# Mix phase: ScalarE and VectorE program order for the output-projection evacuation and the per-head normalised write, prompt loop

A Trainium2 kernel in raw Bass, reviewed for correctness before it was run.

## The reference

~~~python
import math
import jax, jax.numpy as jnp
from jax import lax
import numpy as np
D_MODEL = 1024
BATCH = 1
SEQ = 2048
DEPTH = 1
DEC_BATCH = 1
DEC_SEQ = 32
PAST_LEN = 4096
CHUNK = 64
Q_BLOCK = 128
D_MIX = D_MODEL
RET_HEADS = 4
RET_DK = D_MIX // 2 // RET_HEADS
RET_DV = RET_DK
RET_WIDTH = RET_HEADS * RET_DV
DIFF_HEADS = 4
DIFF_DV = (D_MIX - RET_WIDTH) // DIFF_HEADS
DIFF_DK = DIFF_DV // 2
DIFF_WIDTH = DIFF_HEADS * DIFF_DV
IN_WIDTHS = (RET_HEADS * RET_DK, RET_HEADS * RET_DK, RET_WIDTH, RET_WIDTH,
             2 * DIFF_HEADS * DIFF_DK, 2 * DIFF_HEADS * DIFF_DK, DIFF_WIDTH)
D_IN = sum(IN_WIDTHS)
D_FF = 4 * D_MODEL
ROPE_THETA = 10000.0
NORM_EPS = 1e-6
SUBLN_EPS = 1e-5
NEG_INF = -1e30
kernel_name = 'hybrid_retention_diffattn_stream_step'
def rms_normalize(x, eps):
    xf = x.astype(jnp.float32)
    return xf * lax.rsqrt(jnp.mean(xf * xf, axis=-1, keepdims=True) + eps)
def rmsnorm(x, w, eps=NORM_EPS):
    return (rms_normalize(x, eps) * w.astype(jnp.float32)).astype(x.dtype)
def rope(x, pos):
    d = x.shape[-1]
    inv = ROPE_THETA ** (-jnp.arange(0, d, 2, dtype=jnp.float32) / d)
    ang = pos.astype(jnp.float32)[:, None] * inv[None, :]
    cos = jnp.cos(ang)[None, :, None, :]
    sin = jnp.sin(ang)[None, :, None, :]
    xf = x.astype(jnp.float32)
    x1, x2 = xf[..., : d // 2], xf[..., d // 2:]
    return jnp.concatenate([x1 * cos - x2 * sin, x2 * cos + x1 * sin], axis=-1).astype(x.dtype)
def retention_log_gamma():
    return jnp.log1p(-(2.0 ** (-5.0 - jnp.arange(RET_HEADS, dtype=jnp.float32))))[:, None]
def retention_block(state, q, k, v):
    L = q.shape[2]
    lg = retention_log_gamma()
    idx = jnp.arange(L, dtype=jnp.float32)
    rel = idx[:, None] - idx[None, :]
    decay = jnp.where(rel >= 0, jnp.exp(lg[:, :, None] * jnp.maximum(rel, 0.0)), 0.0)
    scores = jnp.einsum('bhld,bhmd->bhlm', q, k) * decay
    o = jnp.einsum('bhlm,bhmv->bhlv', scores, v)
    o = o + jnp.einsum('bhld,bhdv->bhlv', q * jnp.exp(lg * (idx + 1.0))[:, :, None], state)
    new_state = jnp.exp(lg * L)[..., None] * state + jnp.einsum(
        'bhld,bhlv->bhdv', k * jnp.exp(lg * (L - 1.0 - idx))[:, :, None], v)
    return new_state, o
def retention_scan(state, q, k, v, block_len):
    B, L, H, _ = q.shape
    nc = L // block_len
    def to_blocks(t):
        return t.astype(jnp.float32).reshape(B, nc, block_len, H, t.shape[-1]).transpose(1, 0, 3, 2, 4)
    state, o = lax.scan(lambda s, xs: retention_block(s, *xs), state,
                        (to_blocks(q), to_blocks(k), to_blocks(v)))
    o = o.transpose(1, 0, 3, 2, 4).reshape(B, L, H, v.shape[-1])
    return o, state
def diff_attention_core(q, k, v, mask, lam, subln_w, lambda_init):
    B, Lq = q.shape[:2]
    Lk = k.shape[1]
    s = jnp.einsum('bqhd,bkhd->bhqk', q, k).astype(jnp.float32) * (DIFF_DK ** -0.5)
    s = jnp.where(mask[None, None], s, NEG_INF)
    p = jax.nn.softmax(s, axis=-1).reshape(B, DIFF_HEADS, 2, Lq, Lk)
    a = p[:, :, 0] - lam * p[:, :, 1]
    o = jnp.einsum('bhqk,bkhv->bqhv', a.astype(v.dtype), v)
    o = rms_normalize(o, SUBLN_EPS) * subln_w.astype(jnp.float32) * (1.0 - lambda_init)
    return o.astype(v.dtype)
def hybrid_layer(x, pos, ret_state, k_past, v_past, norm_mix_pre, norm_mix_post, w_in, diff_subln,
                 lambda_q1, lambda_k1, lambda_q2, lambda_k2, w_out, norm_ffn_pre, norm_ffn_post,
                 w_up, w_down, lambda_init):
    B, L, _ = x.shape
    h = rmsnorm(x, norm_mix_pre)
    z = h @ w_in
    cuts = np.cumsum(IN_WIDTHS)[:-1].tolist()
    rq, rk, rv, rg, dq, dk, dv = jnp.split(z, cuts, axis=-1)
    rq = rope(rq.reshape(B, L, RET_HEADS, RET_DK), pos)
    rk = rope(rk.reshape(B, L, RET_HEADS, RET_DK), pos) * (RET_DK ** -0.5)
    rv = rv.reshape(B, L, RET_HEADS, RET_DV)
    block_len = CHUNK if k_past is None else L
    ro, new_ret_state = retention_scan(ret_state.astype(jnp.float32), rq, rk, rv, block_len)
    ro = rms_normalize(ro, NORM_EPS).reshape(B, L, RET_WIDTH)
    ret_out = (jax.nn.silu(rg.astype(jnp.float32)) * ro).astype(x.dtype)
    dq = rope(dq.reshape(B, L, 2 * DIFF_HEADS, DIFF_DK), pos)
    dk = rope(dk.reshape(B, L, 2 * DIFF_HEADS, DIFF_DK), pos)
    dv = dv.reshape(B, L, DIFF_HEADS, DIFF_DV)
    lam = (jnp.exp(jnp.sum(lambda_q1.astype(jnp.float32) * lambda_k1.astype(jnp.float32)))
           - jnp.exp(jnp.sum(lambda_q2.astype(jnp.float32) * lambda_k2.astype(jnp.float32)))
           + lambda_init)
    if k_past is None:
        kpos = jnp.arange(L)
        def query_block(i):
            qb = lax.dynamic_slice_in_dim(dq, i * Q_BLOCK, Q_BLOCK, axis=1)
            qpos = i * Q_BLOCK + jnp.arange(Q_BLOCK)
            mask = kpos[None, :] < (qpos[:, None] // CHUNK + 1) * CHUNK
            return diff_attention_core(qb, dk, dv, mask, lam, diff_subln, lambda_init)
        do = lax.map(query_block, jnp.arange(L // Q_BLOCK))
        do = do.transpose(1, 0, 2, 3, 4).reshape(B, L, DIFF_HEADS, DIFF_DV)
    else:
        k_all = jnp.concatenate([k_past.astype(dk.dtype), dk], axis=1)
        v_all = jnp.concatenate([v_past.astype(dv.dtype), dv], axis=1)
        mask = jnp.ones((L, k_all.shape[1]), dtype=bool)
        do = diff_attention_core(dq, k_all, v_all, mask, lam, diff_subln, lambda_init)
    diff_out = do.reshape(B, L, DIFF_WIDTH)
    mix = jnp.concatenate([ret_out, diff_out], axis=-1) @ w_out
    x = x + rmsnorm(mix, norm_mix_post)
    u = rmsnorm(x, norm_ffn_pre) @ w_up
    f = jnp.square(jax.nn.relu(u)) @ w_down
    x = x + rmsnorm(f, norm_ffn_post)
    return x, dk, dv, new_ret_state
def setup_inputs(seed: int = 0) -> dict:
    key = jax.random.key(seed)
    ks = jax.random.split(key, 20)
    f32 = jnp.float32
    def gain(k, n):
        return 1.0 + 0.02 * jax.random.normal(k, (DEPTH, n), f32)
    return {
        'x_prompt': jax.random.normal(ks[0], (BATCH, SEQ, D_MODEL), f32),
        'x_sample': jax.random.normal(ks[1], (DEC_BATCH, DEC_SEQ, D_MODEL), f32),
        'cache_diff_k': jax.random.normal(ks[2], (DEPTH, DEC_BATCH, PAST_LEN, 2 * DIFF_HEADS, DIFF_DK), f32),
        'cache_diff_v': jax.random.normal(ks[3], (DEPTH, DEC_BATCH, PAST_LEN, DIFF_HEADS, DIFF_DV), f32),
        'state_ret': 0.5 * jax.random.normal(ks[4], (DEPTH, DEC_BATCH, RET_HEADS, RET_DK, RET_DV), f32),
        'norm_mix_pre': gain(ks[5], D_MODEL),
        'norm_mix_post': gain(ks[6], D_MODEL),
        'w_in': jax.random.normal(ks[7], (DEPTH, D_MODEL, D_IN), f32) * D_MODEL ** -0.5,
        'diff_subln': gain(ks[8], DIFF_DV),
        'lambda_q1': 0.1 * jax.random.normal(ks[9], (DEPTH, DIFF_DK), f32),
        'lambda_k1': 0.1 * jax.random.normal(ks[10], (DEPTH, DIFF_DK), f32),
        'lambda_q2': 0.1 * jax.random.normal(ks[11], (DEPTH, DIFF_DK), f32),
        'lambda_k2': 0.1 * jax.random.normal(ks[12], (DEPTH, DIFF_DK), f32),
        'w_out': jax.random.normal(ks[13], (DEPTH, D_MIX, D_MODEL), f32) * D_MIX ** -0.5,
        'norm_ffn_pre': gain(ks[14], D_MODEL),
        'norm_ffn_post': gain(ks[15], D_MODEL),
        'w_up': jax.random.normal(ks[16], (DEPTH, D_MODEL, D_FF), f32) * D_MODEL ** -0.5,
        'w_down': jax.random.normal(ks[17], (DEPTH, D_FF, D_MODEL), f32) * D_FF ** -0.5,
    }
def reference(x_prompt, x_sample, cache_diff_k, cache_diff_v, state_ret, norm_mix_pre, norm_mix_post,
              w_in, diff_subln, lambda_q1, lambda_k1, lambda_q2, lambda_k2, w_out, norm_ffn_pre,
              norm_ffn_post, w_up, w_down):
    Bp, Lp, _ = x_prompt.shape
    Ls = x_sample.shape[1]
    past = cache_diff_k.shape[2]
    pos_prompt = jnp.arange(Lp)
    pos_sample = past + jnp.arange(Ls)
    yp, ys = x_prompt, x_sample
    kp_l, vp_l, sp_l, ks_l, vs_l, ss_l = [], [], [], [], [], []
    for l in range(DEPTH):
        lambda_init = 0.8 - 0.6 * math.exp(-0.3 * l)
        weights = (norm_mix_pre[l], norm_mix_post[l], w_in[l], diff_subln[l], lambda_q1[l], lambda_k1[l],
                   lambda_q2[l], lambda_k2[l], w_out[l], norm_ffn_pre[l], norm_ffn_post[l], w_up[l], w_down[l])
        zero_state = jnp.zeros((Bp, RET_HEADS, RET_DK, RET_DV), jnp.float32)
        yp, kp, vp, sp = hybrid_layer(yp, pos_prompt, zero_state, None, None, *weights, lambda_init)
        ys, kss, vss, sss = hybrid_layer(ys, pos_sample, state_ret[l], cache_diff_k[l], cache_diff_v[l],
                                         *weights, lambda_init)
        kp_l.append(kp); vp_l.append(vp); sp_l.append(sp.astype(x_prompt.dtype))
        ks_l.append(kss); vs_l.append(vss); ss_l.append(sss.astype(state_ret.dtype))
    k_prompt = jnp.stack(kp_l)
    v_prompt = jnp.stack(vp_l)
    ret_state_prompt = jnp.stack(sp_l)
    k_sample = jnp.stack(ks_l)
    v_sample = jnp.stack(vs_l)
    ret_state_sample = jnp.stack(ss_l)
    return (yp, ys, k_prompt, v_prompt, ret_state_prompt, k_sample, v_sample, ret_state_sample)
_drawn_inputs = setup_inputs
def setup_inputs(seed=0):
    import zlib
    import numpy as np
    out = dict(_drawn_inputs(seed))
    spreads = {}
    factors = {'norm_mix_post': 3.687,
     'diff_subln': 4.524,
     'lambda_q1': 6.06,
     'lambda_k1': 8.0,
     'norm_ffn_pre': 13.34,
     'norm_ffn_post': 51.794,
     'lambda_q2': 8.0,
     'lambda_k2': 22.197}
    for name, (base, spread) in spreads.items():
        noise = np.random.default_rng([zlib.crc32(name.encode()), seed]).standard_normal(out[name].shape)
        drawn = base * np.exp(spread * noise) if base else spread * noise
        out[name] = __import__('jax').numpy.asarray(drawn.astype(out[name].dtype))
    for name, factor in factors.items():
        out[name] = (out[name] * factor).astype(out[name].dtype)
    return out
~~~

## The kernel before

This version passed the check below.

Parts that the change does not touch are left out, as marked.

~~~python
import concourse.bass as bass
from concourse import mybir
from contextlib import ExitStack, contextmanager
F32 = mybir.dt.float32
F32R = mybir.dt.float32r
BF16 = mybir.dt.bfloat16
ALU = mybir.AluOpType
ACT = mybir.ActivationFunctionType
AX = mybir.AxisListType
P = 128
CHUNK = 64
RET_HEADS = 4
DIFF_HEADS = 4
HD = 128
DK = 64
NORM_EPS = 1e-6
SUBLN_EPS = 1e-5
LAMBDA_INIT = 0.2
NEG = -1e30
N = 512
@contextmanager
def phase(nc):
# ... lines 23 to 29 left out
class Prep:
    def __init__(self, nc, ctx, tag, banks, d_model, slots, junk=None, in_place=False):
        def sb(name, shape, dt=F32):
            return ctx.enter_context(nc.sbuf_tensor(f"{tag}_{name}", shape, dt))
        def sem(name):
            return nc.alloc_semaphore(f"{tag}_{name}")
# ... lines 36 to 100 left out
class Weights:
    def __init__(self, nc, ctx, tag, chunks, kt, staged=True):
        def sb(name, shape, dt=F32):
            return ctx.enter_context(nc.sbuf_tensor(f"{tag}_{name}", shape, dt))
        def sem(name):
            return nc.alloc_semaphore(f"{tag}_{name}")
# ... lines 107 to 147 left out
def retention_phase(nc, banks, seq, dec, x_p, x_s, gain, w_in, rope_tab, ret_tab, ident_d, state_in,
# ... lines 149 to 151 left out
    with phase(nc) as ctx:
        def sb(name, shape, dt=F32):
            return ctx.enter_context(nc.sbuf_tensor(f"ret_{name}", shape, dt))
        def sem(name):
            return nc.alloc_semaphore(f"ret_{name}")
        Z, T, QT, KT, SC, O = banks[0:2], banks[2:4], banks[4], banks[5], banks[6], banks[7]
# ... lines 158 to 200 left out
        with nc.Block() as block:
# ... lines 202 to 292 left out
            def _(dve):
# ... lines 294 to 299 left out
                def body(t, n, u, dec_tile=False):
                    S = state[1 if dec_tile else 0]
# ... lines 302 to 346 left out
            def _(pe):
                pe.wait_ge(s_const, 64)
                pre.pe_transpose(pe, ident[:], 1)
                def body(t, n, u, dec_tile=False, first=False):
                    S = state[1 if dec_tile else 0]
# ... lines 352 to 389 left out
def diff_projection_phase(nc, banks, seq, dec, x_p, x_s, gain, w_in, rope_tab, ident_d, q_scratch,
                          k_p, v_p, k_s, v_s):
    nt = seq // P
    with phase(nc) as ctx:
        def sb(name, shape, dt=F32):
            return ctx.enter_context(nc.sbuf_tensor(f"dp_{name}", shape, dt))
        def sem(name):
            return nc.alloc_semaphore(f"dp_{name}")
        Z, T = banks[0:3], banks[3:5]
# ... lines 399 to 531 left out
def mix_phase(nc, banks, seq, past, dec, x_p, x_s, q_scratch, ret_scratch, k_p, v_p, k_s, v_s,
# ... lines 533 to 539 left out
    with phase(nc) as ctx:
        def sb(name, shape, dt=F32):
            return ctx.enter_context(nc.sbuf_tensor(f"mix_{name}", shape, dt))
        def sem(name):
            return nc.alloc_semaphore(f"mix_{name}")
        SP_, T, O, Y = banks[0:4], banks[4:6], banks[6], banks[7]
        wt = Weights(nc, ctx, "mixw", 2, 8, staged=False)
        KT = sb("KT", [P, 4, seq])
        V = sb("V", [P, nt, N])
        Sall = sb("S", [P, max(4 * seq, 2 * (past + dec), 8 * N)])
        S = [[Sall[:, (2 * b + m) * seq:(2 * b + m + 1) * seq] for m in range(2)] for b in range(2)]
        Sd = [Sall[:, g * (past + dec):(g + 1) * (past + dec)] for g in range(2)]
        wt.raw = [Sall[:, i * 4 * N:(i + 1) * 4 * N].rearrange("p (k n) -> p k n", k=4) for i in range(2)]
        AT = sb("AT", [P, nt, P])
# ... lines 554 to 564 left out
        nm = [sb(f"nm{b}", [P, 2]) for b in range(2)]
        l = [sb(f"l{b}", [P, 2]) for b in range(2)]
        rl = [sb(f"rl{b}", [P, 2]) for b in range(2)]
        r = [sb(f"r{b}", [P, 1]) for b in range(2)]
        so, mo, ro = sb("so", [P, 1]), sb("mo", [P, 1]), [sb(f"rstd_o{b}", [P, 1]) for b in range(2)]
        sy, my, ry = sb("sy", [P, 1]), sb("my", [P, 1]), sb("ry", [P, 1])
        s_const, s_lamc = sem("constants_loaded"), sem("lambda_steps")
        s_kq = [sem("kq_loaded0"), sem("kq_loaded1")]
        s_q = sem("q_loaded")
        s_vl = [sem(f"v_loaded{t}") for t in range(nt)]
        s_ret = sem("ret_loaded")
        s_x = sem("x_loaded")
        s_x1 = sem("x1_ready")
        s_stored = sem("x1_stored")
        s_ktr = sem("k_and_q_transposed")
        s_kqs = sem("kqT_sbuf")
        s_tfree = [sem("T0_free"), sem("T1_free")]
        s_qk = sem("scores_psum")
        s_sc = sem("scores_sbuf")
        s_nm = sem("neg_max")
        s_e = sem("exp")
        s_rl, s_r = sem("recip_sums"), sem("ratio")
        s_A = sem("combined")
        s_ATp, s_AT = sem("AT_psum"), sem("AT_sbuf")
        s_o = sem("o_psum")
        s_osc = sem("o_scaled")
        s_so, s_mo, s_ro = sem("o_sumsq"), sem("o_meansq"), sem("o_rstd")
        s_mix = sem("mix_head")
        s_mTp, s_mTh, s_mTl = sem("mixT_psum"), sem("mixT_hi"), sem("mixT_lo")
        s_yp, s_y = sem("y_psum"), sem("y_sbuf")
        s_sy, s_my, s_ry, s_yn = sem("y_sumsq"), sem("y_meansq"), sem("y_rstd"), sem("y_normed")
        s_lam2 = sem("lambda_second_sum")
        wv = w_out.rearrange("(k p) n -> k p n", p=P)
        kv = k_p.rearrange("(n p) h d -> n p (h d)", p=P)
        vv = v_p.rearrange("(n p) h d -> n p (h d)", p=P)
        qv = q_scratch.rearrange("(n p) c -> n p c", p=P)
        rv = ret_scratch.rearrange("(n p) c -> n p c", p=P)
        xv = x_p[0].rearrange("(n p) d -> n p d", p=P)
        x1v = x1_scratch.rearrange("(n p) d -> n p d", p=P)
        ckv = cache_k.rearrange("(n p) h d -> n p (h d)", p=P)
        cvv = cache_v.rearrange("(n p) h d -> n p (h d)", p=P)
        def width(t):
            return (t + 1) * P
        def chunks(t):
            return [(m, c, min(N, width(t) - c)) for c in range(0, width(t), N) for m in range(2)]
        qk_first, n_qk = [], 0
        for t, h in items:
            qk_first.append(n_qk)
            n_qk += len(chunks(t))
        def groups(t):
            return [range(g, min(g + 4, t + 1)) for g in range(0, t + 1, 4)]
        t_uses, order = {}, []
        def plan():
            order.append(("k", 0)), order.append(("q", 0))
            for n, (t, h) in enumerate(items):
                if h == 2 and t + 1 < nt:
                    order.append(("k", t + 1)), order.append(("q", t + 1))
                for g in range(len(groups(t))):
                    order.append(("A", n, g))
                if h == 0 and t:
                    order.append(("m", t - 1, 0)), order.append(("m", t - 1, 1))
            order.append(("m", nt - 1, 0)), order.append(("m", nt - 1, 1))
            for i, use in enumerate(order):
                t_uses[use] = i
        plan()
        def bank_of(use):
            return T[t_uses[use] % 2]
        def wait_free(eng, use):
            i = t_uses[use]
            if i >= 2:
                eng.wait_ge(s_tfree[i % 2], i // 2)
        def freed(use):
            return s_tfree[t_uses[use] % 2]
        at_before = []
        a = 0
        for t, h in items:
            at_before.append(a)
            a += len(groups(t))
        at_before.append(a)
        with nc.Block() as block:
            @block.sync
            def _(sp):
                def kqv(t):
                    if t >= 2:
                        sp.wait_ge(s_ktr, 2 * (t - 2) + 1)
                    sp.dma_start(kn[t % 2][:], kv[t]).then_inc(s_kq[t % 2], 16)
                    if t >= 1:
                        sp.wait_ge(s_ktr, 2 * t)
                    sp.dma_start(qn[:], qv[t]).then_inc(s_q, 16)
                    sp.dma_start(V[:, t, :], vv[t]).then_inc(s_vl[t], 16)
                def finish(t):
                    if t < 0:
                        return
                    sp.wait_ge(s_x1, t + 1)
                    sp.dma_start(x1v[t], xr[:]).then_inc(s_stored, 16)
                    sp.wait_ge(s_stored, 16 * (t + 1))
                sp.dma_start(ident[:], ident_d).then_inc(s_const, 16)
                kqv(0)
                for i, row in enumerate(lambdas):
                    sp.dma_start(lam[:, i, :], row.to_broadcast([P, DK])).then_inc(s_const, 16)
                sp.dma_start(subw[:], subln.to_broadcast([P, HD])).then_inc(s_const, 16)
                sp.dma_start(gain_b[:], gain.to_broadcast([P, 1024])).then_inc(s_const, 16)
                wt.load(sp, wv, 0)
                for t in range(nt):
                    if t + 1 < nt:
                        kqv(t + 1)
                    if t >= 1:
                        sp.wait_ge(s_mTp, t)
                    sp.dma_start(mix[:, 0:N], rv[t]).then_inc(s_ret, 16)
                    if t >= 1:
                        finish(t - 2)
                        sp.dma_start(xr[:], xv[t - 1]).then_inc(s_x, 16)
                finish(nt - 2)
                sp.dma_start(xr[:], xv[nt - 1]).then_inc(s_x, 16)
                finish(nt - 1)
            def rstd_y(pool, t):
                pool.wait_ge(s_my, t + 1)
                nc.gpsimd.tensor_tensor(out=ry[:], in0=my[:], in1=half[:], op=ALU.pow).then_inc(s_ry, 1)
            def residual(pool, t):
                pool.wait_ge(s_x, 16 * (t + 1))
                pool.wait_ge(s_yn, t + 1)
                nc.gpsimd.tensor_tensor(out=xr[:], in0=xr[:], in1=y[:], op=ALU.add).then_inc(s_x1, 1)
            @block.gpsimd
            def _(pool):
                nc.gpsimd.memset(half[:], -0.5).then_inc(s_lamc, 1)
                pool.wait_ge(s_lamc, 1)
                def rstd_o(n):
                    pool.wait_ge(s_mo, n + 1)
                    nc.gpsimd.tensor_tensor(out=ro[n % 2][:], in0=mo[:], in1=half[:], op=ALU.pow).then_inc(s_ro, 1)
                for n, (t, h) in enumerate(items):
                    rstd_o(n)
                    if h == 0 and t >= 2:
                        rstd_y(pool, t - 2)
                    if h == 1 and t >= 2:
                        residual(pool, t - 2)
                for t in (nt - 2, nt - 1):
                    rstd_y(pool, t)
                    residual(pool, t)
            def act_mix(act, t):
                act.wait_ge(s_mTp, t + 1)
                for b in range(2):
                    nc.scalar.activation(mTh[:, 4 * b:4 * b + 4, :], bank_of(("m", t, b))[:, :].rearrange(
                        "p (k n) -> p k n", k=4), ACT.Copy).then_inc(s_mTh, 1)
            def act_half(act, t, b):
                if t and b == 0:
                    act.wait_ge(s_x1, t)
                act.wait_ge(s_yp, 2 * t + 1 + b)
                nc.scalar.activation(y[:, b * N:(b + 1) * N], Y[:], ACT.Copy).then_inc(s_y, 1)
                if b == 0:
                    return
                act.wait_ge(s_y, 2 * t + 2)
                nc.scalar.activation(junk[:], y[:], ACT.Square, accum_out=sy[:]).then_inc(s_sy, 1)
                act.wait_ge(s_sy, t + 1)
                nc.scalar.activation(my[:], sy[:], ACT.Copy, scale=1.0 / 1024, bias=NORM_EPS).then_inc(s_my, 1)
            @block.scalar
            def _(act):
                act.wait_ge(s_lamc, 4)
                nc.scalar.activation(le[:], lam[:, 0, 0:2], ACT.Exp).then_inc(s_lamc, 1)
                wt.act_hi(act)
                def kq(t):
                    act.wait_ge(s_ktr, 2 * t + 1)
                    use = ("k", t)
                    nc.scalar.activation(KT[:, :, t * P:(t + 1) * P], bank_of(use)[:, :].rearrange(
                        "p (k n) -> p k n", k=4), ACT.Copy).then_inc(freed(use), 1)
                    act.wait_ge(s_ktr, 2 * t + 2)
                    use = ("q", t)
                    nc.scalar.activation(qTs[t % 2][:], bank_of(use)[:, :].rearrange("p (k n) -> p k n", k=4),
                                         ACT.Copy, scale=float(DK) ** -0.5).then_inc(freed(use), 1)
                def exps(n):
                    t, h = items[n]
                    act.wait_ge(s_nm, n + 1)
                    for m in range(2):
                        nc.scalar.activation(S[n % 2][m][:, 0:width(t)], S[n % 2][m][:, 0:width(t)], ACT.Exp,
                                             bias=nm[n % 2][:, m:m + 1],
                                             accum_out=l[n % 2][:, m:m + 1]).then_inc(s_e, 1)
                kq(0)
                exps(0)
                for n, (t, h) in enumerate(items):
                    if h == 2 and t + 1 < nt:
                        kq(t + 1)
                    for g, blocks in enumerate(groups(t)):
                        use = ("A", n, g)
                        act.wait_ge(s_ATp, at_before[n] + g + 1)
                        if n and g == 0:
                            act.wait_ge(s_o, n)
                        m = len(blocks)
                        nc.scalar.activation(AT[:, 4 * g:4 * g + m, :], bank_of(use)[:, 0:m * P].rearrange(
                            "p (k n) -> p k n", k=m), ACT.Copy).then_inc(freed(use), 1)
                    if n + 1 < ntot:
                        exps(n + 1)
                    act.wait_ge(s_osc, n + 1)
                    nc.scalar.activation(junk[:, 0:HD], osc[:], ACT.Square, accum_out=so[:]).then_inc(s_so, 1)
                    act.wait_ge(s_so, n + 1)
                    nc.scalar.activation(mo[:], so[:], ACT.Copy, scale=1.0 / HD, bias=SUBLN_EPS).then_inc(s_mo, 1)
                    if h == 0 and t >= 2:
                        act_half(act, t - 2, 1)
                    if h == 0 and t:
                        act_mix(act, t - 1)
                    if h == 2 and t:
                        act_half(act, t - 1, 0)
                act_half(act, nt - 2, 1)
                act_mix(act, nt - 1)
                act_half(act, nt - 1, 0)
                act_half(act, nt - 1, 1)
            def dve_mT_lo(dve, t):
                for b in range(2):
                    use = ("m", t, b)
                    dve.wait_ge(s_mTh, 2 * t + 1 + b)
                    if b == 0 and t:
                        dve.wait_ge(s_yp, 2 * t)
                    nc.vector.tensor_tensor(out=mTl[:, 4 * b:4 * b + 4, :], in0=bank_of(use)[:, :].rearrange(
                        "p (k n) -> p k n", k=4), in1=mTh[:, 4 * b:4 * b + 4, :].bitcast(F32),
                        op=ALU.subtract).then_inc(freed(use), 1)
            def dve_y(dve, t):
                dve.wait_ge(s_ry, t + 1)
                nc.vector.scalar_tensor_tensor(out=y[:], in0=y[:], scalar=ry[:], in1=gain_b[:], op0=ALU.mult,
                                               op1=ALU.mult).then_inc(s_yn, 1)
            @block.vector
            def _(dve):
                dve.wait_ge(s_const, 16 * 7)
                dve.wait_ge(s_lamc, 1)
                pair = lam[:, :, :].rearrange("p (a b) d -> p a b d", b=2)
                nc.vector.tensor_tensor(out=pair[:, :, 0, :], in0=pair[:, :, 0, :], in1=pair[:, :, 1, :],
                                        op=ALU.mult).then_inc(s_lamc, 1)
                nc.vector.tensor_scalar(subw[:], subw[:], 1.0 - LAMBDA_INIT, None, ALU.mult)
                dve.wait_ge(s_lamc, 2)
                nc.vector.tensor_reduce(out=nlam[:], in_=lam[:, 0, :], axis=AX.X, op=ALU.add).then_inc(s_lamc, 1)
                dve.wait_ge(s_lamc, 3)
                nc.vector.tensor_reduce(out=rl[0][:, 0:1], in_=lam[:, 2, :], axis=AX.X, op=ALU.add).then_inc(s_lam2, 1)
                dve.wait_ge(s_lam2, 1)
                nc.vector.tensor_copy(lam[:, 0, 0:1], nlam[:])
                nc.vector.tensor_copy(lam[:, 0, 1:2], rl[0][:, 0:1]).then_inc(s_lamc, 1)
                dve.wait_ge(s_lamc, 5)
                nc.vector.tensor_tensor(out=nlam[:], in0=le[:, 1:2], in1=le[:, 0:1], op=ALU.subtract)\
                    .then_inc(s_lamc, 1)
                dve.wait_ge(s_lamc, 6)
                nc.vector.tensor_scalar(nlam[:], nlam[:], -LAMBDA_INIT, None, ALU.add).then_inc(s_lamc, 1)
                dve.wait_ge(s_lamc, 7)
                wt.dve_lo(dve)
                dve.wait_ge(wt.s_lo, 4)
                def copies(n, blocks, first):
                    for i, (m, c, w) in enumerate(blocks):
                        t, h = items[n]
                        j = qk_first[n] + first + i
                        dve.wait_ge(s_qk, j + 1)
                        src, dst = SP_[j % 4], S[n % 2][m]
                        acc = mx[n % 2][:, m, c // N:c // N + 1]
                        if c + w < width(t):
                            last = nc.vector.tensor_scalar(dst[:, c:c + w], src[:, 0:w], 1.0, None, ALU.mult,
                                                           ALU.max, accum_out=acc)
                        else:
                            nc.vector.memset(dst[0:CHUNK, c + w - CHUNK:c + w], NEG)
                            nc.vector.tensor_scalar(dst[0:CHUNK, c:c + w - CHUNK], src[0:CHUNK, 0:w - CHUNK], 1.0,
                                                    None, ALU.mult, ALU.max, accum_out=acc[0:CHUNK])
                            last = nc.vector.tensor_scalar(dst[CHUNK:P, c:c + w], src[CHUNK:P, 0:w], 1.0,
                                                           None, ALU.mult, ALU.max, accum_out=acc[CHUNK:P])
                        last.then_inc(s_sc, 1)
                def negmax(n):
                    t, h = items[n]
                    nch = len(chunks(t)) // 2
                    dve.wait_ge(s_sc, qk_first[n] + 2 * nch)
                    nc.vector.tensor_reduce(out=nm[n % 2][:], in_=mx[n % 2][:, :, 0:nch], axis=AX.X, op=ALU.max,
                                            negate=True).then_inc(s_nm, 1)
                def combine(n):
                    t, h = items[n]
                    b, w = n % 2, width(t)
                    dve.wait_ge(s_e, 2 * n + 2)
                    nc.vector.reciprocal(rl[b][:], l[b][:]).then_inc(s_rl, 1)
                    dve.wait_ge(s_rl, n + 1)
                    nc.vector.scalar_tensor_tensor(out=r[b][:], in0=l[b][:, 0:1], scalar=rl[b][:, 1:2],
                                                   in1=nlam[:], op0=ALU.mult, op1=ALU.mult).then_inc(s_r, 1)
                    dve.wait_ge(s_r, n + 1)
                    for c in range(0, w, N):
                        cols = slice(c, min(c + N, w))
                        nc.vector.scalar_tensor_tensor(out=S[b][0][:, cols], in0=S[b][1][:, cols], scalar=r[b][:],
                                                       in1=S[b][0][:, cols], op0=ALU.mult,
                                                       op1=ALU.add).then_inc(s_A, 1)
                def mix_head(n):
                    t, h = items[n]
                    if h == 0 and t:
                        dve.wait_ge(s_mTp, t)
                    dve.wait_ge(s_ro, n + 1)
                    nc.vector.scalar_tensor_tensor(out=mix[:, N + h * HD:N + (h + 1) * HD], in0=osc[:],
                                                   scalar=ro[n % 2][:], in1=subw[:], op0=ALU.mult,
                                                   op1=ALU.mult).then_inc(s_mix, 1)
                copies(0, chunks(0), 0)
                negmax(0)
                for n, (t, h) in enumerate(items):
                    blocks = chunks(items[n + 1][0]) if n + 1 < ntot else []
                    if n >= 1:
                        mix_head(n - 1)
                        dve.wait_ge(s_ATp, at_before[n])
                    copies(n + 1, blocks[:len(blocks) // 2], 0)
                    combine(n)
                    copies(n + 1, blocks[len(blocks) // 2:], len(blocks) // 2)
                    if n + 1 < ntot:
                        negmax(n + 1)
                    if h == 1 and t >= 2:
                        dve_y(dve, t - 2)
                    dve.wait_ge(s_o, n + 1)
                    nc.vector.tensor_scalar(osc[:], O[:, 0:HD], rl[n % 2][:, 0:1], None, ALU.mult).then_inc(s_osc, 1)
                    if h == 0 and t:
                        dve_mT_lo(dve, t - 1)
                mix_head(ntot - 1)
                dve_y(dve, nt - 2)
                dve_mT_lo(dve, nt - 1)
                dve_y(dve, nt - 1)
            def pe_mix(pe, t, n_mix):
                pe.wait_ge(s_mix, n_mix)
                pe.wait_ge(s_ret, 16 * (t + 1))
                for b in range(2):
                    use = ("m", t, b)
                    wait_free(pe, use)
                    for k in range(4):
                        last = nc.tensor.transpose(bank_of(use)[:, k * P:(k + 1) * P],
                                                   mix[:, (4 * b + k) * P:(4 * b + k + 1) * P], ident[:])
                last.then_inc(s_mTp, 1)
            def pe_quarter(pe, t, q):
                b, k0 = q // 2, 4 * (q % 2)
                if q == 0:
                    if t == 0:
                        pe.wait_ge(wt.s_lo, 4)
                    for i in range(2):
                        pe.wait_ge(freed(("m", t, i)), t_uses[("m", t, i)] // 2 + 1)
                if k0 == 0 and (t or b):
                    pe.wait_ge(s_y, 2 * t + b)
                for k in range(k0, k0 + 4):
                    for p, (l, r) in enumerate(parts(mTh, mTl, wt.hi, wt.lo)):
                        last = nc.tensor.matmul(Y[:], l[:, k, :], r[:, b, k, :], start=(k == 0 and p == 0),
                                                stop=(k == 7 and p == 2))
                if k0:
                    last.then_inc(s_yp, 1)
            @block.tensor
            def _(pe):
                pe.wait_ge(s_const, 16 * 7)
                def transposes(use, src, sem_in, count):
                    wait_free(pe, use)
                    pe.wait_ge(sem_in, count)
                    for k in range(4):
                        last = nc.tensor.transpose(bank_of(use)[:, k * P:(k + 1) * P], src[:, k * P:(k + 1) * P],
                                                   ident[:])
                    last.then_inc(s_ktr, 1)
                def kq(t):
                    transposes(("k", t), kn[t % 2], s_kq[t % 2], 16 * (t // 2 + 1))
                    transposes(("q", t), qn, s_q, 16 * (t + 1))
                def scores(n, first, end):
                    if n >= ntot:
                        return
                    t, h = items[n]
                    if h == 0 and first == 0:
                        for use in (("k", t), ("q", t)):
                            pe.wait_ge(freed(use), t_uses[use] // 2 + 1)
                    for i, (m, c, w) in list(enumerate(chunks(t)))[first:end]:
                        j = qk_first[n] + i
                        if j >= 4:
                            pe.wait_ge(s_sc, j - 3)
                        rows = slice(m * DK, (m + 1) * DK)
                        nc.tensor.matmul(SP_[j % 4][:, 0:w], qTs[t % 2][rows, h, :], KT[rows, h, c:c + w],
                                         start=True, stop=True).then_inc(s_qk, 1)
                def weigh(n, ahead):
                    t, h = items[n]
                    gs = groups(t)
                    if h == 0:
                        pe.wait_ge(s_vl[t], 16)
                    def tr(g):
                        use = ("A", n, g)
                        wait_free(pe, use)
                        pe.wait_ge(s_A, at_before[n] + g + 1)
                        for i, kb in enumerate(gs[g]):
                            last = nc.tensor.transpose(bank_of(use)[:, i * P:(i + 1) * P],
                                                       S[n % 2][0][:, kb * P:(kb + 1) * P], ident[:])
                        last.then_inc(s_ATp, 1)
                    tr(0)
                    for g in range(len(gs)):
                        if g + 1 < len(gs):
                            tr(g + 1)
                        scores(n + 1, ahead + g, ahead + g + 1)
                        if n and g == 0:
                            pe.wait_ge(s_osc, n)
                        use = ("A", n, g)
                        pe.wait_ge(freed(use), t_uses[use] // 2 + 1)
                        for kb in gs[g]:
                            last = nc.tensor.matmul(O[:, 0:HD], AT[:, kb, :], V[:, kb, h * HD:(h + 1) * HD],
                                                    start=(kb == 0), stop=(kb == t))
                    last.then_inc(s_o, 1)
                    scores(n + 1, ahead + len(gs), None)
                kq(0)
                scores(0, 0, None)
                for n, (t, h) in enumerate(items):
                    half = len(chunks(items[n + 1][0])) // 2 if n + 1 < ntot else 0
                    ahead = half + (half + 1) // 2
                    if h < 3:
                        scores(n + 1, 0, ahead)
                    if h and t:
                        pe_quarter(pe, t - 1, h - 1)
                    if h == 0 and t >= 2:
                        pe_quarter(pe, t - 2, 3)
                    if h == 3:
                        scores(n + 1, 0, ahead)
                    if h == 2 and t + 1 < nt:
                        kq(t + 1)
                    weigh(n, ahead)
                    if h == 0 and t:
                        pe_mix(pe, t - 1, 4 * t)
                pe_quarter(pe, nt - 2, 3)
                pe_mix(pe, nt - 1, ntot)
                for q in range(4):
                    pe_quarter(pe, nt - 1, q)
        keys = past + dec
        D = dk_tiles
        kslots = [kn[0][:], kn[1][:], y[:, 0:N], y[:, N:2 * N]]
        d_small, d_q = sem("d_small_loaded"), sem("d_q_loaded")
        d_k = [sem(f"d_k_loaded{i}") for i in range(4)]
        d_v = [sem(f"d_v_loaded{i}") for i in range(nt)]
        d_tr, d_free = sem("d_transposed"), [sem("d_T0_free"), sem("d_T1_free")]
        d_qk, d_sc, d_nm, d_e = sem("d_scores_psum"), sem("d_scores_sbuf"), sem("d_neg_max"), sem("d_exp")
        d_rl, d_r, d_A = sem("d_recip_sums"), sem("d_ratio"), sem("d_combined")
        d_zero, d_av = sem("d_padding_zero"), sem("d_key_tile_weighed")
        d_osc, d_so, d_mo, d_ro, d_mix = (sem("d_o_scaled"), sem("d_o_sumsq"), sem("d_o_meansq"),
                                          sem("d_o_rstd"), sem("d_mix"))
        d_hi, d_yp, d_y, d_sy, d_my, d_ry, d_yn, d_x1, d_st = (
            sem("d_mixT_hi"), sem("d_y_psum"), sem("d_y_sbuf"), sem("d_y_sumsq"), sem("d_y_meansq"),
            sem("d_y_rstd"), sem("d_y_normed"), sem("d_x1_ready"), sem("d_x1_stored"))
        kslices = min(4, seq // N)
        def key_rows(i):
            return dec if i == D - 1 else P
        def dchunk(c):
            return range(4 * c, min(4 * c + 4, D)), min(N, keys - c * N)
        def d_bank(i):
            return T[i % 2]
        with nc.Block() as block:
            @block.sync
            def _(sp):
                sp.dma_start(qn[:], qv[nt]).then_inc(d_q, 16)
                sp.dma_start(xr[0:dec, :], x_s[0]).then_inc(d_small, 16)
                sp.dma_start(mix[0:dec, 0:N], rv[nt][0:dec, :]).then_inc(d_small, 16)
                for i in range(D):
                    n = key_rows(i)
                    if i >= 4:
                        sp.wait_ge(d_tr, 1 + i - 3)
                    sp.dma_start(kslots[i % 4][0:n, :], k_s.rearrange("p h d -> p (h d)") if i == D - 1
                                 else ckv[i]).then_inc(d_k[i % 4], 16)
                    if i < nt:
                        sp.dma_start(V[0:n, i, :], cvv[i]).then_inc(d_v[i], 16)
                for i in range(nt, D):
                    n = key_rows(i)
                    sp.wait_ge(d_av, i - nt + 1)
                    sp.dma_start(V[0:n, i % nt, :], v_s.rearrange("p h d -> p (h d)") if i == D - 1
                                 else cvv[i]).then_inc(d_v[i % nt], 16)
                sp.wait_ge(d_x1, 1)
                sp.dma_start(x1v[nt][0:dec, :], xr[0:dec, :]).then_inc(d_st, 16)
                sp.wait_ge(d_st, 16)
            @block.gpsimd
            def _(pool):
                if D > nt:
                    pool.wait_ge(d_av, D - nt)
                nc.gpsimd.memset(AT[:, (D - 1) % nt, :], 0.0).then_inc(d_zero, 1)
                pool.wait_ge(d_mo, 1)
                nc.gpsimd.tensor_tensor(out=ro[0][:], in0=mo[:], in1=half[:], op=ALU.pow).then_inc(d_ro, 1)
                pool.wait_ge(d_my, 1)
                nc.gpsimd.tensor_tensor(out=ry[:], in0=my[:], in1=half[:], op=ALU.pow).then_inc(d_ry, 1)
                pool.wait_ge(d_small, 32)
                pool.wait_ge(d_yn, 1)
                nc.gpsimd.tensor_tensor(out=xr[:], in0=xr[:], in1=y[:], op=ALU.add).then_inc(d_x1, 1)
            @block.scalar
            def _(act):
                act.wait_ge(d_tr, 1)
                nc.scalar.activation(qTs[0][:], d_bank(0)[:, :].rearrange("p (k n) -> p k n", k=4),
                                     ACT.Copy, scale=float(DK) ** -0.5).then_inc(d_free[0], 1)
                for i in range(D):
                    c, n = i // 4, key_rows(i)
                    act.wait_ge(d_tr, 2 + i)
                    if i % 4 == 0 and c >= kslices:
                        act.wait_ge(d_qk, 2 * (c - kslices) + 2)
                    col = (c % kslices) * N + (i % 4) * P
                    nc.scalar.activation(KT[:, :, col:col + n], d_bank(1 + i)[:, :].rearrange(
                        "p (k n) -> p k n", k=4)[:, :, 0:n], ACT.Copy).then_inc(d_free[(1 + i) % 2], 1)
                act.wait_ge(d_nm, 1)
# ... lines 1043 to 1168 left out
def ffn_phase(nc, banks, seq, dec, x1_scratch, w_up, w_down, gain_pre, gain_post, ident_d, y_p, y_s):
    nt = seq // P
    F = w_up.shape[1]
    GW = 256
    FG = GW // P
    G = F // GW
# ... lines 1175 to 1177 left out
    with phase(nc) as ctx:
        def sb(name, shape, dt=F32):
            return ctx.enter_context(nc.sbuf_tensor(f"ffn_{name}", shape, dt))
        def sem(name):
            return nc.alloc_semaphore(f"ffn_{name}")
# ... lines 1183 to 1546 left out
def hybrid_stream_step(nc, ins, outs, seq, past, dec):
    y_p, y_s, k_p, v_p, state_p, k_s, v_s, state_s = outs
    banks = [nc.alloc_psum_tensor(f"bank{i}", [P, N], F32) for i in range(8)]
    ret_scratch = nc.dram_tensor("ret_scratch", (seq + P, N), F32, kind="Internal").ap()
    q_scratch = nc.dram_tensor("q_scratch", (seq + P, N), F32, kind="Internal").ap()
    x1_scratch = nc.dram_tensor("x1_scratch", (seq + P, 1024), F32, kind="Internal").ap()
# ... lines 1553 to 1564 left out
_INS = ["x_prompt", "x_sample", "cache_diff_k", "cache_diff_v", "state_ret", "norm_mix_pre", "norm_mix_post",
        "w_in", "diff_subln", "lambda_q1", "lambda_k1", "lambda_q2", "lambda_k2", "w_out", "norm_ffn_pre",
        "norm_ffn_post", "w_up", "w_down"]
def kernel(**inputs):
# ... lines 1569 to 1577 left out
    for name, a in given.items():
        a = _np.ascontiguousarray(a)
        arrays[f"in_{name}_dram"] = a
        ins[name] = nc.dram_tensor(f"in_{name}_dram", a.shape, _mybir.dt.from_np(a.dtype), kind="ExternalInput").ap()
    shapes = [(1, seq, 1024), (1, dec, 1024), (1, 1, seq, 8, DK), (1, 1, seq, 4, HD), (1, 1, 4, HD, HD),
              (1, 1, dec, 8, DK), (1, 1, dec, 4, HD), (1, 1, 4, HD, HD)]
    outs = [nc.dram_tensor(f"out_{i}_dram", s, F32, kind="ExternalOutput").ap() for i, s in enumerate(shapes)]
# ... lines 1585 to 1588 left out
~~~

## The change

The edit reorders work inside the prompt loop of `mix_phase` so that engines wait less on each other. ScalarE now evacuates a finished half of the output projection (`act_half`) before it starts the item's attention-transpose copies, so PSUM bank `Y` is released to TensorE sooner. VectorE delays `mix_head(n - 1)` until the next item's score copies, the combine and the negated max are issued, so the `s_ro` round trip through ScalarE and GpSimd is hidden behind that work. No arithmetic changes.

~~~diff
--- before.py
+++ after.py
@@ -741,8 +741,12 @@
                 exps(0)
                 for n, (t, h) in enumerate(items):
                     if h == 2 and t + 1 < nt:
                         kq(t + 1)
+                    if h == 2 and t:
+                        act_half(act, t - 1, 0)
+                    if h == 0 and t >= 2:
+                        act_half(act, t - 2, 1)
                     for g, blocks in enumerate(groups(t)):
                         use = ("A", n, g)
                         act.wait_ge(s_ATp, at_before[n] + g + 1)
                         if n and g == 0:
@@ -755,14 +759,10 @@
                     act.wait_ge(s_osc, n + 1)
                     nc.scalar.activation(junk[:, 0:HD], osc[:], ACT.Square, accum_out=so[:]).then_inc(s_so, 1)
                     act.wait_ge(s_so, n + 1)
                     nc.scalar.activation(mo[:], so[:], ACT.Copy, scale=1.0 / HD, bias=SUBLN_EPS).then_inc(s_mo, 1)
-                    if h == 0 and t >= 2:
-                        act_half(act, t - 2, 1)
                     if h == 0 and t:
                         act_mix(act, t - 1)
-                    if h == 2 and t:
-                        act_half(act, t - 1, 0)
                 act_half(act, nt - 2, 1)
                 act_mix(act, nt - 1)
                 act_half(act, nt - 1, 0)
                 act_half(act, nt - 1, 1)
@@ -851,15 +851,16 @@
                 negmax(0)
                 for n, (t, h) in enumerate(items):
                     blocks = chunks(items[n + 1][0]) if n + 1 < ntot else []
                     if n >= 1:
-                        mix_head(n - 1)
                         dve.wait_ge(s_ATp, at_before[n])
                     copies(n + 1, blocks[:len(blocks) // 2], 0)
                     combine(n)
                     copies(n + 1, blocks[len(blocks) // 2:], len(blocks) // 2)
                     if n + 1 < ntot:
                         negmax(n + 1)
+                    if n >= 1:
+                        mix_head(n - 1)
                     if h == 1 and t >= 2:
                         dve_y(dve, t - 2)
                     dve.wait_ge(s_o, n + 1)
                     nc.vector.tensor_scalar(osc[:], O[:, 0:HD], rl[n % 2][:, 0:1], None, ALU.mult).then_inc(s_osc, 1)
~~~

## The check

The check is the build for the chip, then a run in the instruction-level simulator with its race detector on. The run must end, and the outputs must be finite and agree with the reference within bounds. The ways it can end:

A. it passes
B. a data race: two accesses to the same memory (SBUF, PSUM or DRAM) that nothing orders, a PSUM bank conflict among them
C. a semaphore race: a wait that different increments can meet, or an increment or clear that is not ordered with a wait and can change what the wait sees
D. deadlock or hang: instructions wait on each other for ever, whether the build finds the cycle, the simulator stops, or the run times out
E. NaN or inf turns up in an output or on the way
F. wrong values: finite, but they differ from the reference by more than the check allows
G. a read of memory that was never written or still holds another tile's data, or an access out of bounds
H. the build refuses the kernel: no space, an operand or instruction that the hardware rules do not allow, or a check of the builder such as low-precision accumulation
I. the chip stops the program with an error

## The review, before the run

Items are taken as n = 4t + h. Only program order on ScalarE and VectorE changes, so the questions are new wait cycles and orderings that the old positions supplied.

**Deadlock, `act_half(t - 1, 0)` at n = 4t+2.**
- It waits for `s_yp` ≥ 2t-1, raised by `pe_quarter(t-1, 1)`. On TensorE that precedes `kq(t + 1)` and `weigh(n)`, so ScalarE's later `AT` copies are not needed.
- `scores(n + 1, 0, ahead)` comes before the quarter and waits on `s_sc`. Those copies sit around `combine(4t+2)`, which needs `s_e`. `exps(4t+2)` ran in ScalarE's iteration 4t+1, so this is closed.
- `act.wait_ge(s_x1, t)` here asks for t-1, which is `residual(t-2)`. That follows `rstd_o(4t+1)` and needs `dve_y(t-2)` of VectorE iteration 4t+1. ScalarE finished iteration 4t+1 only after `osc(4t+1)`, which VectorE issues after that `dve_y`. Closed.

**Deadlock, `act_half(t - 2, 1)` at n = 4t.** It waits for `s_yp` ≥ 2t-2 from `pe_quarter(t-2, 3)`, which precedes `weigh(4t)` and has no `s_y` wait because k0 = 4. Its predecessor quarter 2 waits `s_y` ≥ 2t-3, raised in ScalarE iteration 4t-2.

**Deadlock, late `mix_head`.**
- `pe_mix(pe, t - 1, 4 * t)` needs `mix_head(4t-1)`, now behind all copies of item 4t+1. Every score of that item is issued by the end of `weigh(4t)`, before `pe_mix`.
- `mix_head(4t)` waits `s_mTp` ≥ t in VectorE iteration 4t+1; `pe_mix(t-1)` ends TensorE iteration 4t.
- The counts are unchanged: one `s_mix`, `s_ro` and `s_osc` per item, two `s_y` per tile.

**Buffers.**
- `Y`: quarter 0 waits `s_y` ≥ 2t' and quarter 2 waits 2t'+1, so no PE write meets the ScalarE read.
- `y`, `sy`, `my`: the `s_x1` wait still orders reuse after the residual and `rstd_y`.
- `junk`: each Square is followed by a wait on `s_so` or `s_sy`.
- `mTh`: `act_mix` still follows `s_mTp`, which follows quarter 3 of the previous tile.
- `S`: rewriting the other slot relies on `dve.wait_ge(s_ATp, at_before[n])` and the earlier `s_e` wait, not on `mix_head`.
- `nm`, `mx`, `l`: their previous readers were closed by the `s_e` wait in `combine(n-1)` or by VectorE's own order before `s_nm`.
- `mo`: GpSimd reads it, then `s_ro`, `mix_head(n-1)`, `osc(n)` and `s_osc` lead to the next ScalarE write.
- `ro`: slot n%2 is rewritten only after `osc(n)`, two items after its reader.
- T banks: `t_uses` is unchanged, and ScalarE still frees k, q and A in plan order.

**Least trusted place: `osc`.** `mix_head(n-1)` reads `osc`, and soon afterwards `nc.vector.tensor_scalar(osc[:], O[:, 0:HD], ...)` writes it.

Before the change, `mix_head` preceded `combine`, so the `s_o` wait also proved it complete through `s_A`. Now it follows `combine`, and `s_o` proves nothing about it. Only VectorE's program order protects this write after read; ScalarE's read of `osc` is still covered by `s_ro`.

The Trainium skill ("VectorE: DVE Perf Modes") says that an op does not start until the previous op's pipeline has emptied. Its measured same-engine hazards are reads after writes. A write after a read is therefore safe in order. A strict detector could still object, and the existing `dve.wait_ge(wt.s_lo, 4)` shows the author sometimes waits for such a pair.

**Shapes, rules, numerics.** No operand, dtype or tile changes. On the last item `blocks` is empty, and the tail still issues `mix_head(ntot - 1)`. All `mix_head` inputs start at partition 0.

Chances: A 76%, B 14%, C 1%, D 5%, E 1%, F 1%, G 1%, H 1%, I 0%.

Forecast: A

## The result

The version failed with a data race.

~~~text
RaceCondition: Single-core race (core 0)
WRITE(mix_osc) without proper synchronization with prior op READ(mix_osc) which is DVE instruction #464, but this WRITE is only synchronized with DVE instructions through #462.
Prior Instruction I-3178 : DVE TensorScalarPtr wait:S[mix_o_rstd]>=1 out=[dt.float32@mix_mix_set+512:[[1024, 128], [1, 128]]] in=[dt.float32@mix_osc_set:[[128, 128], [1, 128]], dt.float32@mix_rstd_o0_set:[[1, 128], [1, 1]], dt.float32@mix_subw_set:[[128, 128], [1, 128]]] op0=AluOpType.mult reverse0=False op1=AluOpType.mult reverse1=False apply_transpose=False is_tensor_scalar_addr=False is_scalar_tensor_tensor=True is_tensor_tensor_scan=False negate_second_output=False  update:S[mix_mix_head]++1
Current Instruction I-3180 : DVE TensorScalarPtr wait:S[mix_o_psum]>=2 out=[dt.float32@mix_osc_set:[[128, 128], [1, 128]]] in=[dt.float32@bank6_set:[[512, 128], [1, 128]], dt.float32@mix_rl1_set:[[2, 128], [1, 1]]] op0=AluOpType.mult reverse0=False op1=AluOpType.bypass reverse1=False apply_transpose=False is_tensor_scalar_addr=False is_scalar_tensor_tensor=False is_tensor_tensor_scan=False negate_second_output=False  update:S[mix_o_scaled]++1
~~~

## The repair

A later version passed the same check. Against the failing version:

~~~diff
--- before.py
+++ after.py
@@ -856,18 +856,20 @@
                     copies(n + 1, blocks[:len(blocks) // 2], 0)
                     combine(n)
                     copies(n + 1, blocks[len(blocks) // 2:], len(blocks) // 2)
                     if n + 1 < ntot:
                         negmax(n + 1)
                     if n >= 1:
                         mix_head(n - 1)
                     if h == 1 and t >= 2:
                         dve_y(dve, t - 2)
+                    if n >= 1:
+                        dve.wait_ge(s_mix, n)
                     dve.wait_ge(s_o, n + 1)
                     nc.vector.tensor_scalar(osc[:], O[:, 0:HD], rl[n % 2][:, 0:1], None, ALU.mult).then_inc(s_osc, 1)
                     if h == 0 and t:
                         dve_mT_lo(dve, t - 1)
                 mix_head(ntot - 1)
                 dve_y(dve, nt - 2)
                 dve_mT_lo(dve, nt - 1)
                 dve_y(dve, nt - 1)
             def pe_mix(pe, t, n_mix):
~~~

## Why

The fault is the new place of `mix_head(n - 1)` in the VectorE loop. It now stands after `copies`, `combine(n)` and `negmax(n + 1)`. After it, only `dve_y` on some trips and `dve.wait_ge(s_o, n + 1)` come before `nc.vector.tensor_scalar(osc[:], O[:, 0:HD], ...)`. The first instruction reads `osc` through `in0=osc[:]`. The second overwrites `osc`. No wait on VectorE proves that the read has finished.

The message can be counted to a trip. The prior instruction waits for `mix_o_rstd` at 1, uses `mix_rstd_o0` and writes `mix` at column 512, so it is `mix_head(0)`. The current instruction waits for `mix_o_psum` at 2 and uses `mix_rl1`, so it is the `osc` write of n = 1. The pair is therefore in trip n = 1.

On that trip t = 0 and `chunks(0)` has two blocks, so each `copies` call handles one. What VectorE has been told by then is this:

- `s_o` ≥ 2 comes from `weigh(1)`, which waited `s_A` for `combine(1)`. This proves VectorE complete through `combine(1)` only.
- `negmax(2)` waited for `s_sc` at `qk_first[2]` + 2 = 6. This proves VectorE complete through the last copy of item 2.
- `mix_head(0)` comes after both. It raises `s_mix`, but the only wait on `s_mix` in the printed prompt code is TensorE's, in `pe_mix`.

The message says the write is ordered only "through #462" while the read is #464. If the numbers count engine instructions and leave out waits, #462 is that last copy, #463 is `negmax(2)` and #464 is `mix_head(0)`. The numbering rule itself is not shown.

The same gap exists on every trip with n ≥ 1. Nothing that raises `s_o` for item n depends on an instruction after `mix_head(n - 1)`, and `dve_y` waits only on `s_ry`. The tool reports the first case.

Before the change, `mix_head(n - 1)` stood ahead of the copies and of `combine(n)`. The `s_A` increments, then `s_o`, then the wait before the `osc` write carried its completion along. The `s_sc` wait in `negmax` did so too when there was a next item. No printed VectorE line waited for `mix_head` itself. The order of the code supplied the cover.

The repair adds `if n >= 1: dve.wait_ge(s_mix, n)` just before the `s_o` wait. `mix_head` raises `s_mix` once per call, so after `mix_head(n - 1)` the total is n, reached only when that instruction has completed. The wait names exactly the read that was open. At n = 0 there is no earlier head, hence the guard. The wait cannot deadlock, because the increment comes from an instruction earlier in VectorE's own order. It adds a real ordering and does not merely hide the pair from the detector.

The repair changes nothing else. The moved `act_half` calls and the late `mix_head` both remain, and that version passed. The ScalarE half of the change plays no part in the reported pair: both instructions are VectorE's, and on trip n = 1, where t = 0, neither moved `act_half` call has been issued.

The evidence does not settle whether the two instructions would ever overlap harmfully, nor what the repaired order gains in time. Returning `mix_head` to its old place should also clear this report, since that order passed before. That variant with the ScalarE moves kept is not run.

## On a chip

No chip run is shown, so what is established is only that the checker objects. By the model of held instructions in the Trainium skill ("VectorE: DVE Perf Modes"), the `osc` write would wait for all earlier VectorE work on trips that have copies: its PSUM read starts at partition 0, while the last PSUM read before it, `src[CHUNK:P, 0:w]`, starts at partition 64. On the last trip `blocks` is empty and that hold is absent; the stale data that the page measures between two VectorE instructions comes from reads after a write, so nothing shown settles this write after a read.

## The review in hindsight

The review found the exact pair and the exact reason: "Now it follows `combine`, and `s_o` proves nothing about it. Only VectorE's program order protects this write after read". It then chose A and left B at 14%.

The step that went wrong is "A write after a read is therefore safe in order." That answers a question about the chip, while the check runs a race detector. It also leaned on "an op does not start until the previous op's pipeline has emptied", although the skill page adds that an op which is not held starts earlier.

The code pointed the other way. The review itself cited `dve.wait_ge(wt.s_lo, 4)`, which stands between `wt.dve_lo` and copies into `S`, the memory that `wt.raw` aliases. The old order also covered this very pair through `s_A` and `s_o`. With the cover gone and no VectorE wait on `s_mix`, the forecast should have been B.

Its other orderings and its deadlock reasoning agree with the repaired version, which kept both moves and passed.

## What to carry to other kernels

When an instruction is moved later on its own engine, list the waits that used to prove it complete, including those that did so only because a later semaphore increment followed it. Then look at the next write to each buffer it reads, and at the next access to each buffer it writes. If only program order on the same engine separates the two, this race detector can report the pair, as it did here for a write after a read on VectorE. Here a wait on the reader's own completion semaphore, counted to that trip, closed it.
